# A change to a kernel

A Trainium2 kernel in Tile. Each change is traced through the code before it is run; then its result is given, and at the end why.

## The inputs

From the reference program:

~~~python
D_MODEL = 1024
BATCH = 1
SEQ = 512
DEPTH = 2
PLE_DIM = 256
EPS = 1e-6
MLA_HEADS = 4
MLA_Q_RANK = 384
MLA_KV_RANK = 256
MLA_NOPE = 128
MLA_ROPE = 64
MLA_V = 128
MLA_WIDTH = MLA_HEADS * MLA_V
ROPE_THETA = 10000.0
Q_BLOCK = 128
GLA_HEADS = 4
GLA_DK = 64
GLA_DV = 128
GLA_WIDTH = GLA_HEADS * GLA_DV
GLA_GATE_RANK = 16
GLA_TAU = 16.0
GLA_CHUNK = 64
D_MIX = MLA_WIDTH + GLA_WIDTH
IN_SPLITS = (
    MLA_Q_RANK,
    MLA_KV_RANK,
    MLA_ROPE,
    MLA_WIDTH,
    GLA_HEADS * GLA_DK,
    GLA_HEADS * GLA_DK,
    GLA_WIDTH,
    GLA_GATE_RANK,
    GLA_GATE_RANK,
    GLA_WIDTH,
)
D_IN = sum(IN_SPLITS)
HEAD_DIM = 64
N_ATTN_HEADS = 8
ATTN_WIDTH = N_ATTN_HEADS * HEAD_DIM
DILATED_PATTERNS = ((128, 1), (512, 4), (2048, 16))
NEG_INF = -1e30
N_DELTA_HEADS = 4
DELTA_DK = 128
DELTA_DV = 128
DELTA_K_WIDTH = N_DELTA_HEADS * DELTA_DK
DELTA_V_WIDTH = N_DELTA_HEADS * DELTA_DV
DELTA_CONV = 4
DELTA_CHUNK = 64
MIX_WIDTH = ATTN_WIDTH + DELTA_V_WIDTH
D_FF = 2816
def setup_inputs(seed=0):
    out = dict(first_inputs(seed))
    for name, value in second_inputs(seed + 1).items():
        if name != "x":
            out[name + "_2"] = value
    return out
def setup_inputs(seed=0):
    import zlib
    import numpy as np
    out = dict(_drawn_inputs(seed))
    spreads = {}
    factors = {'mla_q_norm': 8.0, 'mla_kv_norm': 8.0, 'ple_norm': 5.507, 'ffn_conv_b_2': 4.492}
    for name, (base, spread) in spreads.items():
        noise = np.random.default_rng([zlib.crc32(name.encode()), seed]).standard_normal(out[name].shape)
        drawn = base * np.exp(spread * noise) if base else spread * noise
        out[name] = __import__('jax').numpy.asarray(drawn.astype(out[name].dtype))
    for name, factor in factors.items():
        out[name] = (out[name] * factor).astype(out[name].dtype)
    return out
~~~

## The kernel

This version passes the check below. Parts that the changes do not touch are left out, as marked.

~~~python
from contextlib import ExitStack
import numpy as np
import concourse.bass as bass
import concourse.tile as tile
from concourse import mybir
F32 = mybir.dt.float32
F32R = mybir.dt.float32r
I32 = mybir.dt.int32
AF = mybir.ActivationFunctionType
ALU = mybir.AluOpType
AX = mybir.AxisListType
PSUM = bass.MemoryType.PSUM
DRAM = bass.MemoryType.DRAM
P = 128
SEQ = 512
NT = SEQ // P
D = 1024
KT = D // P
EPS = 1e-6
LAYERS = 2
D_FF = 2816
NPAIR = D_FF // P
NEG = -1e30
WR, WH, NRT = 2, 4, 4
# ... lines 25 to 29 left out
W_TOTAL = LAYERS * sum(W1_SIZES)
def shape_consts():
    r = np.arange(P)
    same = (r[:, None] // 64) == (r[None, :] // 64)
# ... lines 34 to 58 left out
    at, o = {}, 0
    for n, v in cst2.items():
        at[n] = (o, v.shape[1])
# ... lines 62 to 75 left out
N_GAIN = 13
# ... lines 77 to 80 left out
def body(ctx, tc, a, out, plan, n1=LAYERS, n2=LAYERS, dbg=None):
# ... lines 82 to 84 left out
    def pool(name, stack, bufs=1, **kw):
        return stack.enter_context(tc.tile_pool(name=name, bufs=bufs, reuse_waits="tile", **kw))
    acts = pool("acts", ctx)
    wts = pool("wts", ctx)
    ops = pool("ops", ctx)
    base = pool("base", ctx)
    wraw = pool("wraw", ctx)
    sml = pool("sml", ctx, bufs=4)
    wk = pool("wk", ctx, bufs=2)
    dr = ctx.enter_context(tc.tile_pool(name="dr", bufs=2, space=DRAM))
    psum = ctx.enter_context(tc.tile_pool(name="psum", bufs=1, space=PSUM))
    banks, turn = {}, {}
    def deal(**roles):
        banks.clear()
        banks.update(roles)
    def bank(role):
        b = banks[role]
        i = turn[role] = (turn.get(role, -1) + 1) % len(b)
        return psum.tile([P, 512], F32, tag=f"b{b[i]}", name=f"ps_{role}")
    deal(mm=(0, 1, 2, 3), tr=(4, 5, 6, 7))
    ident = base.tile([P, P], F32, name="ident")
    powm = base.tile([P, 4], F32, name="powm")
    nc.gpsimd.memset(powm, -0.5)
    ones = base.tile([P, 4], F32, name="ones")
# ... lines 109 to 111 left out
    def take(n, pick):
        o = off[0]
        off[0] += P * n
        plan.append((n, pick))
        with tc.high_priority(offset=lead[0]):
            raw = wraw.tile([P, 1024], F32, tag="wr", name="wr", bufs=WR)
            nc.sync.dma_start(raw[:, :n], a["w"][o:o + P * n].rearrange("(p n) -> p n", p=P))
            hi = wts.tile([P, 1024], F32R, tag="wh", name="wh", bufs=WH)
            lo = wts.tile([P, 1024], F32R, tag="wl", name="wl", bufs=WH)
            nc.scalar.copy(hi[:, :n], raw[:, :n])
            nc.vector.tensor_tensor(lo[:, :n], raw[:, :n], hi[:, :n].bitcast(F32), ALU.subtract)
        return hi, lo
    def take_n(name, l, cols, kts):
        c = len(cols)
        g = max(1, 1024 // c)
        res = []
        for i in range(0, len(kts), g):
            ks = kts[i:i + g]
            def pick(I, ks=ks):
                w = I[name][l][:, cols]
                return np.concatenate([w[k * P:(k + 1) * P] for k in ks], 1)
            hi, lo = take(c * len(ks), pick)
            for j in range(len(ks)):
                res.append((hi[:, j * c:(j + 1) * c], lo[:, j * c:(j + 1) * c]))
        return res
    def take_t(name, l, colsets, kt):
        def pick(I):
            w = I[name][l]
            return np.concatenate(
                [w[k * P:(k + 1) * P][:, c] for c in colsets for k in range(kt)], 1)
        hi, lo = take(P * kt * len(colsets), pick)
        res = []
        for i in range(len(colsets)):
            res.append([(hi[:, (i * kt + k) * P:(i * kt + k + 1) * P],
                         lo[:, (i * kt + k) * P:(i * kt + k + 1) * P]) for k in range(kt)])
        return res
    def mm3(ps, l, r, start, stop):
        nc.tensor.matmul(ps, l[0], r[0], start=start, stop=False)
        nc.tensor.matmul(ps, l[0], r[1], start=False, stop=False)
        nc.tensor.matmul(ps, l[1], r[0], start=False, stop=stop)
    def cut(pair, sl):
        return pair[0][:, sl], pair[1][:, sl]
    def tsl(t, n=P):
        return slice(t * n, (t + 1) * n)
    def v4(ap):
        return ap.rearrange("p (t c) -> p t c", t=NT)
    def mid(ap, n):
        return ap.unsqueeze(1).to_broadcast([ap.shape[0], n, ap.shape[1]])
    def end(ap, n):
        return ap.unsqueeze(2).to_broadcast([P, ap.shape[1], n])
    late = []
    def flush():
        with tc.high_priority(offset=0):
            while late:
                late.pop(0)()
    steps = []
    def later(n, fn):
        steps.append([n, fn])
    def tick():
        for s in steps:
            s[0] -= 1
        while True:
            due = [s for s in steps if s[0] <= 0]
            if not due:
                return
            steps.remove(due[0])
            due[0][1]()
    def settle():
        while steps:
            tick()
    def n_out(w, xk, c, evac, k_outer=False, then={}):
        nk = len(w)
        if k_outer:
            pss = [bank("mm") for _ in range(NT)]
            for k in range(nk):
                for t in range(NT):
                    mm3(pss[t][:, :c], cut(xk[k], tsl(t)), w[k], k == 0, k == nk - 1)
            for t in range(NT):
                evac(t, pss[t])
            return
        for t in range(NT):
            ps = bank("mm")
            for k in range(nk):
                mm3(ps[:, :c], cut(xk[k], tsl(t)), w[k], k == 0, k == nk - 1)
                tick()
            if late:
                late.pop(0)()
            evac(t, ps)
            if t in then:
                then[t]()
    def t_out(w, xk, evac):
        nk = len(w)
        ps = bank("mm")
        for k in range(nk):
            mm3(ps, w[k], xk[k], k == 0, k == nk - 1)
            tick()
        flush()
        evac(ps)
# ... lines 210 to 222 left out
    def t_out_halves(ws, xk):
        pss = [bank("mm") for _ in ws]
        for hf in range(2):
            sl = slice(hf * 256, hf * 256 + 256)
            for w, ps in zip(ws, pss):
                for k in range(len(w)):
                    mm3(ps[:, sl], w[k], cut(xk[k], sl), k == 0, k == len(w) - 1)
                flush()
        return pss
    def split(src, hi, lo):
        nc.scalar.copy(hi, src)
        nc.vector.tensor_tensor(lo, src, hi.bitcast(F32), ALU.subtract)
    def split_scaled(src, s, hi, lo):
        nc.scalar.activation(hi, src, AF.Copy, scale=s)
        nc.vector.scalar_tensor_tensor(lo, src, s, hi.bitcast(F32), ALU.mult, ALU.subtract)
    def flip(src, n=NT, role="tr", w=P):
        ps = bank(role)
        for j in range(n):
            nc.tensor.transpose(ps[:w, tsl(j)], src[:, tsl(j, w)], ident)
        return ps
    def rstd(ss, w, inv_n, pl=sml, bufs=4):
        r = pl.tile([P, 4], F32, tag="rstd", name="rstd", bufs=bufs)
        nc.gpsimd.tensor_scalar(r[:, :w], ss, inv_n, EPS, ALU.mult, ALU.add)
        r2 = sml.tile([P, 4], F32, tag="rstd2", name="rstd2")
        nc.gpsimd.tensor_tensor(r2[:, :w], r[:, :w], powm[:, :w], ALU.pow)
        return r2
    def sumsq(src, junk):
        ss = sml.tile([P, 1], F32, tag="ss", name="ss")
        nc.scalar.activation(junk, src, AF.Square, accum_out=ss)
        return ss
    H0, H1 = slice(0, 512), slice(512, 1024)
    def rstd2(halves, junk):
        ss = sml.tile([P, 2], F32, tag="ss2", name="ss2")
        r = sml.tile([P, 2], F32, tag="r2h", name="r2h")
        for i in range(2):
            nc.scalar.activation(junk[i], halves[i], AF.Square, accum_out=ss[:, i:i + 1])
            nc.gpsimd.tensor_scalar(r[:, i:i + 1], ss[:, i:i + 1], 1.0 / D, r[:, 0:1] if i else EPS, ALU.mult, ALU.add)
        r2 = sml.tile([P, 1], F32, tag="r2o", name="r2o")
        nc.gpsimd.tensor_tensor(r2, r[:, 1:2], powm[:, :1], ALU.pow)
        return r2
    def load_x(pl, src):
        x = pl.tile([P, NT, D], F32, name="x")
        for t in range(NT):
            nc.sync.dma_start(x[:, t], src[:, t])
        return x
    def gain_row(pl, i):
        g = pl.tile([P, D], F32, tag="gain", name="gain", bufs=2)
        nc.sync.dma_start(g, a["gain"][i:i + 1, :].partition_broadcast(P))
        return g
    def act_tiles():
        xh = [acts.tile([P, 4, SEQ], F32R, tag="xh", name="xh", bufs=2) for _ in range(2)]
        xl = [acts.tile([P, 4, SEQ], F32R, tag="xl", name="xl", bufs=2) for _ in range(2)]
        return xh, xl
    def op_tile(i, name, dt_=F32R):
        return ops.tile([P, 4, SEQ], dt_, tag=f"op{i}", name=name, bufs=2)
    def op_tiles():
        return [op_tile(0, "x2h") for _ in range(2)], [op_tile(1, "x2l") for _ in range(2)]
    def klist(xt):
        xh, xl = xt
        return [(xh[k // 4][:, k % 4], xl[k // 4][:, k % 4]) for k in range(KT)]
    def norm_t(halves, gain, t, xt, pl=wk, bufs=2, r=None):
        xn = [pl.tile([P, 512], F32, tag="xn", name="xn", bufs=bufs) for _ in range(2)]
        if r is None:
            r = rstd2(halves, xn)
        for h, sl in enumerate((H0, H1)):
            nc.vector.scalar_tensor_tensor(xn[h], halves[h], r, gain[:, sl], ALU.mult, ALU.mult)
        def flips():
            for h in range(2):
                ps = flip(xn[h])
                split(v4(ps), xt[0][h][:, :, tsl(t)], xt[1][h][:, :, tsl(t)])
        late.append(flips)
    def two(ap):
        return [ap[:, H0], ap[:, H1]]
    def tmp(n=512):
        return wk.tile([P, 512], F32, tag="th", name="th")[:, :n]
    def rope(src, cs, sn, dst):
        H = src.shape[1]
        t2 = tmp(H * 64).rearrange("p (h d) -> p h d", h=H)
        nc.vector.tensor_tensor(dst, src, mid(cs, H), ALU.mult)
        sv = src.rearrange("p h (s d) -> p h s d", s=2)
        for s in range(2):
            nc.vector.tensor_tensor(t2[:, :, tsl(s, 32)], sv[:, :, 1 - s], mid(sn[:, tsl(s, 32)], H), ALU.mult)
        nc.vector.tensor_tensor(dst, dst, t2, ALU.add)
    def silu2(src, dst, n):
        th = tmp(n)
        nc.scalar.activation(th, src, AF.Tanh, scale=0.5)
        nc.vector.scalar_tensor_tensor(dst, th, 1.0, src, ALU.add, ALU.mult)
    def heads(ap, h=4):
        return ap.rearrange("p (h d) -> p h d", h=h)
    def block1():
        with ExitStack() as c1:
            b1 = pool("b1", c1)
            CS = b1.tile([P, NT, 64], F32, name="CS")
            SN = b1.tile([P, NT, 64], F32, name="SN")
            cst1 = b1.tile([P, 96 + SEQ], F32, name="cst1")
            inv1, scan, diag2 = cst1[:, 0:32], cst1[:, 32:32 + SEQ], cst1[:, 32 + SEQ:96 + SEQ]
            icst1 = b1.tile([P, P], I32, name="icst1")
            amask = [b1.tile([P, NT, P], F32, name=f"amask{i}") for i in range(2)]
            xt = act_tiles()
            with ExitStack() as c0:
                p0 = pool("p0", c0)
                x = p0.tile([P, NT, D], F32, name="x")
# ... lines 325 to 327 left out
                xj = p0.tile([P, D], F32, name="xj")
                def norm0(t):
                    norm_t(two(x[:, t]), g, t, xt, p0, 2, rstd(sumsq(x[:, t], xj), 1, 1.0 / D, p0, 1)[:, 0:1])
# ... lines 331 to 343 left out
                posi = p0.tile([P, NT], I32, name="posi")
                nc.sync.dma_start(posi, a["pos"])
                posf = p0.tile([P, NT], F32, name="posf")
                nc.vector.tensor_copy(posf, posi)
                ang = p0.tile([P, NT, 32], F32, name="ang")
                kk = p0.tile([P, NT, 32], F32, name="kk")
                ki = p0.tile([P, NT, 32], I32, name="ki")
# ... lines 351 to 375 left out
    def rng1(i):
        return np.arange(o1[i], o1[i + 1])
    def first_w(l, kts=range(KT), before=()):
        return [*before, *take_n("w_in", l, np.concatenate([rng1(i) for i in (1, 2, 7, 8)]), kts)]
    def layer1(l, xt, xd, CS, SN, cst, pss):
# ... lines 381 to 383 left out
        with ExitStack() as cl:
# ... lines 385 to 387 left out
            par = pl.tile([P, 4], F32, name="par")
# ... lines 389 to 391 left out
            def gt(tag, n):
                return pc.tile([P, SEQ], F32, tag=tag, name=tag, bufs=n)
            def pair4(i, name):
                return [op_tile(i, name) for _ in range(2)]
            def pairs(hl):
                return [(hl[0][:, k], hl[1][:, k]) for k in range(4)]
            qn = pair4(0, "qn")
            cqh, cql = pair4(1, "cq")
            qr = pl.tile([P, 4, SEQ], F32R, name="qr")
            kr = [pl.tile([P, SEQ], F32R, name=f"kr{i}") for i in range(2)]
            early = pl.tile([P, 2048], F32, tag="vmh", name="early", bufs=1)
# ... lines 403 to 406 left out
            lgr = pl.tile([P, 1024], F32R, name="lgr")
# ... lines 408 to 410 left out
            gqk = pl.tile([P, 4, SEQ], F32, tag="gqk", name="gqk", bufs=1)
            gq, gk = (gqk[:, 0], gqk[:, 1]), (gqk[:, 2], gqk[:, 3])
            gv = pc.tile([P, NT, 512], F32, name="gv")
            sgg = pc.tile([P, NT, 512], F32, name="sgg")
            sga = pl.tile([P, 4, SEQ], F32, name="sga")
            F, B = slice(0, 64), slice(64, 128)
            yt = []
            nbias = pl.tile([P, 4], F32, name="nbias")
# ... lines 419 to 436 left out
            def gla_scale(h):
                b = gs[h]["b"]
                bv = b.rearrange("p (n c) -> p n c", c=64)
                ref = sml.tile([P, 3, 8], F32, tag="ref", name="ref", bufs=2)
# ... lines 441 to 446 left out
                dec = sml.tile([P, 8], F32, tag="dec", name="dec", bufs=3)
# ... lines 448 to 463 left out
            def gla_scores(h):
# ... lines 465 to 469 left out
                A = amask[h % 2]
# ... lines 471 to 478 left out
            def gla_state(h):
# ... lines 480 to 485 left out
                S = pc.tile([P, 8, P], F32, tag="S", name="S", bufs=1)
# ... lines 487 to 497 left out
            def gla_own(h):
                gs[h]["o"] = o = bank("og")
                for t in range(NT):
                    nc.tensor.matmul(o[:, tsl(t)], gs[h]["A"][:, t], gv[:, t, tsl(h)], start=t == 0, stop=False)
            def gla_past(h):
                o, qe, S = (gs[h][n] for n in ("o", "qe", "S"))
                for n in range(8):
                    nc.tensor.matmul(o[tsl(n % 2, 64), tsl(n // 2)], qe[:, tsl(n, 64)], S[:, n],
                                     start=False, stop=n >= 6)
            def gla_norm(h):
                o = gs[h]["o"]
                y = gt("y", 1)
                ss = sml.tile([P, 4], F32, tag="ss4", name="ss4")
                for t in range(NT):
                    nc.scalar.activation(y[:, tsl(t)], o[:, tsl(t)], AF.Square, accum_out=ss[:, t:t + 1])
                r = rstd(ss, 4, 1.0 / P)
                for t in range(NT):
                    nc.scalar.activation(y[:, tsl(t)], o[:, tsl(t)], AF.Copy, scale=r[:, t:t + 1])
                nc.vector.tensor_tensor(sgg[:, :, tsl(h)], v4(y), sgg[:, :, tsl(h)], ALU.mult)
            def gla_out(h):
                ps = bank("og")
                for t in range(NT):
                    nc.tensor.transpose(ps[:, tsl(t)], sgg[:, t, tsl(h)], ident)
                split(ps, yt[0][1][:, h], yt[1][1][:, h])
            ckh = pc.tile([P, 2, SEQ], F32R, name="ckh")
            ckl = pc.tile([P, 2, SEQ], F32R, name="ckl")
            def normed(ps, n, gain):
                x = tmp(n)
                r = rstd(sumsq(ps[:, :n], x), 1, 1.0 / n)
                nc.vector.scalar_tensor_tensor(x, ps[:, :n], r[:, 0:1], gain, ALU.mult, ALU.mult)
                return x
            def ev_q(t, ps):
                x = normed(ps, 384, q_gain)
                def flips():
                    pt = flip(x, 3)
                    split(heads(pt[:, :384], 3), cqh[:, 0:3, tsl(t)], cql[:, 0:3, tsl(t)])
                late.append(flips)
            def ev_kv(t, ps):
                x = normed(ps, 256, kv_gain)
                rp = sml.tile([P, 160], F32, tag="rp", name="rp", bufs=1)
# ... lines 538 to 556 left out
            def ev_gg(t, ps):
                silu2(ps, sgg[:, t], 512)
                nc.vector.scalar_tensor_tensor(heads(sgg[:, t]), heads(sgg[:, t]), 0.5, mid(o_gain, 4),
                                               ALU.mult, ALU.mult)
            def do_gqk(j):
                for dst, i, s in ((gq, 4, 0.125), (gk, 5, 1.0)):
                    w, = take_t("w_in", l, [rng(i)[tsl(j)]], KT)
                    t_out(w, xk, lambda ps, d=dst[j], s=s: nc.scalar.activation(d, ps, AF.Copy, scale=s))
            def do_ga(h):
                w, = take_t("w_in", l, [rng(3)[tsl(h)]], KT)
                t_out(w, xk, lambda ps: silu2(ps, sga[:, h], 512))
# ... lines 568 to 571 left out
            def do_qn(hp):
                ws = take_t("w_uq", l, [nope(2 * hp), nope(2 * hp + 1)], 3)
                for i, w in enumerate(ws):
                    t_out(w, cq, lambda ps, h=2 * hp + i: split_scaled(ps, qs, qn[0][:, h], qn[1][:, h]))
            def ev_qr(t, ps):
                both = tmp()
                src, rq = both[:, 0:256], both[:, 256:512]
                nc.scalar.activation(src, ps[:, :256], AF.Copy, scale=qs)
                rope(heads(src), CS[:, t], SN[:, t], heads(rq))
                pt = flip(rq, 4, w=64)
                nc.scalar.copy(qr[F, :, tsl(t)], v4(pt[F]))
                nc.vector.tensor_tensor(qr[B, :, tsl(t)], v4(pt[F]), qr[F, :, tsl(t)].bitcast(F32), ALU.subtract)
            kn = []
            def do_kn():
                kn.extend(pair4(1, "kn"))
                ws = take_t("w_ukv", l, [np.arange(h * 256, h * 256 + P) for h in range(4)], 2)
                for h, w in enumerate(ws):
                    t_out(w, ck, lambda ps, h=h: split(ps, kn[0][:, h], kn[1][:, h]))
            vm = []
            def do_vm():
                vm.append(pl.tile([P, NT, 512], F32R, tag="vmh", name="vmh", bufs=1))
                vm.append(pl.tile([P, NT, 512], F32R, tag="gqk", name="vml", bufs=1))
                n_out(take_n("w_ukv", l, np.concatenate([np.arange(h * 256 + P, h * 256 + 256) for h in range(4)]),
                             range(2)), ck, 512, lambda t, ps: split_scaled(ps, 0.5, vm[0][:, t], vm[1][:, t]))
# ... lines 596 to 636 left out
            def scores(h, hf):
                es = []
                for i in range(2):
# ... lines 640 to 644 left out
                    mx = sml.tile([P, 1], F32, tag="mx", name="mx")
                    nc.vector.tensor_reduce(mx, s, AX.X, ALU.max, negate=True)
                    e = pa.tile([P, 512], F32, tag="e", name="e", bufs=EB)
                    ls = sml.tile([P, 1], F32, tag="ls", name="ls")
# ... lines 649 to 653 left out
            def weigh(es):
                ph = pa.tile([P, NT, 256], F32R, tag="ph", name="ph", bufs=PB)
                pl_ = pa.tile([P, NT, 256], F32R, tag="pl", name="pl", bufs=PB)
                for b in range(2):
                    ps = bank("pt")
                    for j in range(2):
                        for i in range(2):
                            nc.tensor.transpose(ps[:, tsl(2 * j + i)], es[i][:, tsl(2 * b + j)], ident)
                    split(heads(ps, 2), ph[:, 2 * b:2 * b + 2], pl_[:, 2 * b:2 * b + 2])
                return ph, pl_
            def values(h, hf, pp):
                sl = slice(hf * 256, hf * 256 + 256)
                o = bank("o")[:, :256]
                for j in range(NT):
                    mm3(o, (vm[0][:, j, tsl(h)], vm[1][:, j, tsl(h)]), (pp[0][:, j], pp[1][:, j]), j == 0, j == NT - 1)
                y = pa.tile([P, 256], F32, tag="y", name="y", bufs=2)
                nc.vector.tensor_tensor(y, o, sga[:, h, sl], ALU.mult)
                split(y, yt[0][0][:, h, sl], yt[1][0][:, h, sl])
# ... lines 672 to 683 left out
        with ExitStack() as co:
# ... lines 685 to 692 left out
                def ev(t, ps, c=c):
                    xs = x[:, t, c * 512:c * 512 + 512]
                    nc.vector.tensor_tensor(xs, ps, xs, ALU.add)
                    if c == 1:
                        with tc.high_priority(offset=0):
                            norm_t(two(x[:, t]), g, t, x2)
# ... lines 699 to 701 left out
            pj = [po.tile([P, NT, 512], F32, name=f"pj{c}") for c in range(2)]
# ... lines 703 to 709 left out
            xn = dr.tile([P, NT, D], F32, tag="xd", name="xd")
            for c in range(2):
                w = take_n("w_ple_gate", l, np.arange(c * 512, c * 512 + 512), range(KT))
                def ev(t, ps, c=c):
# ... lines 714 to 718 left out
                    if c == 1:
                        with tc.high_priority(offset=150):
                            if last:
                                xn_ = [po.tile([P, 512], F32, tag="xn", name="xn", bufs=4) for _ in range(2)]
# ... lines 723 to 732 left out
    def rng2(i):
        return np.arange(o2[i], o2[i + 1])
    def z_w(l, j):
        two_ = [rng2(i)[2 * j:2 * j + 2] for i in (7, 8)]
        return take_n("w_in_2", l, np.concatenate([rng2(6)[j * 256:j * 256 + 256], *two_]), range(KT))
    def block2(xt, xd, pss):
        with ExitStack() as c2:
            b2 = pool("b2", c2)
            def rt():
                return b2.tile([P, SEQ], F32, tag="rt", name="rt", bufs=NRT)
            par = []
            row = []
            for l in range(LAYERS):
                p_ = b2.tile([P, PAR2], F32, name=f"par2_{l}")
                nc.sync.dma_start(p_, a["par2"][l])
                par.append(p_)
                r_ = b2.tile([P, ROW2], F32, name=f"row2_{l}")
                nc.sync.dma_start(r_, a["row2"][l:l + 1, :].partition_broadcast(P))
                row.append(r_)
            dA = [dr.tile([P, 4, 256], F32, name=f"dA{l}", bufs=1) for l in range(LAYERS)]
            dT = [[dr.tile([P, 4, 256], F32, name=f"dT{l}{i}", bufs=1) for i in range(2)] for l in range(LAYERS)]
            zt = tmp()
            nc.gpsimd.memset(zt, 0.0)
            for l in range(n2):
# ... lines 757 to 763 left out
    def mix2(l, rt, xt, par, row, dA, dT, pss):
# ... lines 765 to 767 left out
        with ExitStack() as cm:
            pm = pool(f"pm{l}", cm)
            deal(mm=(0, 1, 2), tr=(3,), d=(4, 5, 6, 7), pv=(4,), qv=(5,), dS=(6, 7), po=(3,),
                 s=(0, 1, 4), pt=(2, 5), o=(3,), mo=(6, 7))
            cst2 = pm.tile([P, CONSTS["cst2"].shape[1]], F32, name="cst2")
            nc.sync.dma_start(cst2, a["cst2"])
            def cc(n):
                return cst2[:, CST2[n][0]:CST2[n][0] + CST2[n][1]]
            def gt(tag, n):
                return pm.tile([P, SEQ], F32, tag=tag, name=tag, bufs=n)
            def dt():
                return gt("dt", 8)
            def s16(nm):
                return pm.tile([P, 4, NT], F32, name=nm)
            def f16(ap):
                return ap.rearrange("p h t -> p (h t)")
            F, B = slice(0, 64), slice(64, 128)
            HF = (F, B)
            def b64(ap):
                return ap.rearrange("p (n c) -> p n c", c=64)
            d_gain, a_log, dt_b = row[:, 0:128], row[:, 128:132], row[:, 132:136]
            half_w = pm.tile([P, 48], F32, name="half_w")
# ... lines 790 to 793 left out
            for j in range(2):
                def ev(t, ps, j=j):
                    zs, th = z[t][:, tsl(j, 256)], tmp(256)
                    hs = slice(2 * j, 2 * j + 2)
                    silu2(ps[:, :256], th if j else zs, 256)
# ... lines 799 to 817 left out
            nc.vector.tensor_scalar(beta, beta, 0.5, 0.5, ALU.mult, ALU.add)
            nc.vector.tensor_tensor(aa, aa, end(dt_b, NT), ALU.add)
            nc.scalar.activation(e1, aa, AF.Abs)
            nc.scalar.activation(e1, e1, AF.Exp, scale=-1.0)
# ... lines 822 to 824 left out
            ea = pm.tile([P, 4], F32, name="ea")
            nc.scalar.activation(ea, a_log, AF.Exp)
            nc.vector.tensor_scalar(ea, ea, -1.0, None, ALU.mult)
            nc.vector.tensor_tensor(graw, sp, end(ea, NT), ALU.mult)
            ngraw = s16("ngraw")
            nc.vector.tensor_scalar(ngraw, graw, -1.0, None, ALU.mult)
            decl = pm.tile([P, 4, NT, 2], F32, name="decl")
            kd, eg = s16("kd"), s16("eg")
            def decays():
                ps = bank("d")
                nc.tensor.matmul(ps[:, 0:16], cc("tri"), f16(graw), start=True, stop=True)
                nc.tensor.matmul(ps[:, 16:32], cc("same"), f16(graw), start=True, stop=True)
# ... lines 837 to 840 left out
                        nc.tensor.matmul(pd[:, hs, :, u ^ g], cc("same")[:, 64 * u:64 * u + 1].to_broadcast([P, P]),
                                         graw[:, hs], start=True, stop=True)
                nc.vector.tensor_copy(f16(eg), ps[:, 0:16])
                nc.vector.tensor_tensor(f16(kd), ps[:, 16:32], f16(eg), ALU.subtract)
                nc.scalar.activation(kd, kd, AF.Exp)
                nc.scalar.activation(eg, eg, AF.Exp)
                nc.scalar.activation(decl, pd, AF.Exp)
            later(6, decays)
            ordered = cm.enter_context(ExitStack())
            ordered.enter_context(tc.manual_schedule(engines={mybir.EngineType.PE}))
            def conv_silu(m, ps, dst):
                with tc.high_priority(offset=0):
                    conv_silu_(m, ps, dst)
            def chunks(ap):
                return ap.rearrange("p (t u c) -> p t u c", t=NT, u=2)
            def conv_silu_(m, ps, dst):
                acc = gt("cv", 5)
                nc.scalar.activation(acc, ps, AF.Copy, scale=half_w[:, 4 * m + 3:4 * m + 4])
                for j in range(1, 4):
                    nc.vector.scalar_tensor_tensor(acc[:, j:], ps[:, :SEQ - j], half_w[:, 4 * m + 3 - j:4 * m + 4 - j],
                                                   acc[:, j:], ALU.mult, ALU.add)
                th = tmp()
                nc.scalar.activation(th, acc, AF.Tanh)
                if m % 4 < 2:
                    nc.vector.scalar_tensor_tensor(dst, th, 1.0, acc, ALU.add, ALU.mult)
                else:
                    for u in range(2):
                        nc.vector.scalar_tensor_tensor(chunks(dst)[:, :, 1 - u], chunks(th)[:, :, u], 1.0,
                                                       chunks(acc)[:, :, u], ALU.add, ALU.mult)
            def dn(m, dst):
                w, = take_t("w_in_2", l, [o_[3] + np.arange(m * P, m * P + P)], KT)
                t_out(w, xk, lambda ps: conv_silu(m, ps, dst))
            low = {"A": 0, "qT": 0, "ET": 1, "kN": 1}
            def set4(tag, dt_=F32):
                if tag in low:
                    return op_tile(low[tag], tag, dt_)
                return pm.tile([P, 4, SEQ], dt_, tag=tag, name=tag, bufs=1)
            def rows(ap):
                return [ap[:, i] for i in range(4)]
            wT_, ET_, kN, qT = set4("A"), set4("ET"), rows(set4("kN")), rows(set4("qT"))
            nc.gpsimd.memset(ET_, 0.0)
            kT = rows(set4("kT"))
            EA = set4("lo")
            E, A = EA[:, 0:2], EA[:, 2:4]
            ssk, ssq = s16("ssk"), s16("ssq")
            sv, sa, sk = s16("sv"), s16("sa"), s16("sk")
            cq, cq2 = s16("cq"), s16("cq2")
            def k_rows(h):
                nc.scalar.copy(kN[h], flip(kT[h]))
                sq = tmp()
                for t in range(NT):
                    nc.scalar.activation(sq[:, tsl(t)], kN[h][:, tsl(t)], AF.Square, accum_out=ssk[:, h, t:t + 1])
                rk = rstd(ssk[:, h], 4, 1.0)
                nc.vector.tensor_tensor(sv[:, h], beta[:, h], rk[:, :4], ALU.mult)
                nc.vector.tensor_tensor(sa[:, h], sv[:, h], rk[:, :4], ALU.mult)
                nc.vector.tensor_tensor(sk[:, h], sa[:, h], eg[:, h], ALU.mult)
            def k_heads():
                for h in range(4):
                    dn(4 + h, kT[h])
                    later(10, lambda h=h: k_rows(h))
                    if h % 2:
                        later(2 if h == 1 else 1, lambda g=h // 2: log_decays(g))
                        later(11, lambda g=h // 2: k_scores(g))
            tri = cc("tri")
            dk = [None, None]
            def log_decays(g):
                M = bank("d")
# ... lines 908 to 918 left out
            def k_scores(g):
                G, d = bank("d"), dk[g]
                for i in range(8):
                    for p in HF:
                        kc = chunks(kT[2 * g + i // NT])[:, i % NT, HF.index(p)]
                        nc.tensor.matmul(G[p, tsl(i, 64)], kc, kc, start=True, stop=True)
                nc.vector.tensor_tensor(d, d, G, ALU.mult)
                nc.vector.tensor_tensor(b64(A[:, g]), b64(d), end(f16(sa[:, 2 * g:2 * g + 2]), 64), ALU.mult)
                nc.sync.dma_start(dA[:, 2 * g:2 * g + 2], A[:, g].rearrange("p (h c) -> p h c", h=2))
                if g:
                    invert()
            def diag(d, u):
                row_ = 4 * 256
                return bass.AP(d.tensor, d.offset + 16 * (u * row_ + u % 4), [[64, 16], [row_, 16], [1, 16]])
            def invert():
                LR = dt().rearrange("p (b r c) -> p b r c", b=2, r=16)
# ... lines 935 to 937 left out
                nc.sync.dma_start(Rb, a["eye16"])
                tmpb = tmp(256).rearrange("p (r c) -> p r c", r=16)
                for j in range(15):
                    n = 15 - j
# ... lines 942 to 950 left out
            def q_rows(h):
                ps = bank("d")[:, :256]
                for t in range(NT):
                    for u, p in enumerate(HF):
                        nc.tensor.matmul(ps[p, tsl(t, 64)], chunks(kT[h])[:, t, u], chunks(qT[h])[:, t, u],
                                         start=True, stop=True)
                for u, p in enumerate(HF):
                    nc.vector.tensor_tensor(chunks(ET_[p, h])[:, :, u], b64(ps[p]), b64(E[p, h // 2, tsl(h % 2, 256)]),
                                            ALU.mult)
                sq, ps = tmp(), flip(qT[h])
                for t in range(NT):
                    nc.scalar.activation(sq[:, tsl(t)], ps[:, tsl(t)], AF.Square, accum_out=ssq[:, h, t:t + 1])
                rq = rstd(ssq[:, h], 4, 1.0)
                nc.vector.tensor_scalar(cq[:, h], rq[:, :4], float(P ** -0.5), None, ALU.mult)
                nc.vector.tensor_tensor(cq2[:, h], cq[:, h], cq[:, h], ALU.mult)
            vs = rows(set4("vs"))
            aqT = pm.tile([P, 4, SEQ], F32, name="aqT")
            akT = pm.tile([P, 4, SEQ], F32, name="akT")
            av = pm.tile([P, NT, SEQ], F32, name="av")
            cs2 = gt("cs", 1)
            nc.sync.dma_start(cs2, a["rope"])
            cos, sin = v4(cs2[:, 0:256]), v4(cs2[:, 256:512])
            w_v = []
            def ev_a(dst, s):
                def ev(t, ps):
                    r = gt("cv", 5)
                    rope(heads(ps, 8), cos[:, t], sin[:, t], heads(r, 8))
                    def turned():
                        nc.scalar.activation(dst[:, :, tsl(t)], v4(flip(r)), AF.Copy, scale=s)
                        if dst is akT and t == NT - 1:
                            operands()
                    later(7, turned)
                return ev
            def v_rows(t, role="mm"):
                ps = bank(role)
                for k in range(KT):
                    mm3(ps, cut(xk[k], tsl(t)), w_v[k], k == 0, k == KT - 1)
                    tick()
                nc.scalar.copy(av[:, t], ps)
            def halves(f):
                ps = bank("d"), bank("d")
                for i in range(8):
                    for p, b in zip(HF, ps):
                        f(i, p, b)
                return tuple(zip(HF, ps))
            uN = []
            def merge_start():
                uN.append(pm.tile([P, NT, SEQ], F32, tag="kT", name="uN", bufs=1))
                for g in range(2):
                    merge(g, 46 + 2 * g)
            def merge(g, wait):
                T, TT = dt(), dt()
                for x, d in ((T, dT[0]), (TT, dT[1])):
                    nc.sync.dma_start(x.rearrange("p (h c) -> p h c", h=2), d[:, 2 * g:2 * g + 2])
                X, Tk = dt(), dt()
                As = Tk, A[:, g]
                for A_, m in zip(As, ("m16", "m32")):
                    nc.gpsimd.tensor_tensor(b64(A_), b64(A[:, g]), mid(cc(m), 8), ALU.mult)
                def left(A_):
                    for p, ps in halves(lambda i, p, b: nc.tensor.matmul(
                            b[p, tsl(i, 64)], A_[p, tsl(i, 64)], TT[p, tsl(i, 64)], start=True, stop=True)):
                        nc.scalar.copy(X[p], ps[p])
                def right():
                    for p, ps in halves(lambda i, p, b: nc.tensor.matmul(
                            b[p, tsl(i, 64)], T[p, tsl(i, 64)], X[p, tsl(i, 64)], start=True, stop=True)):
                        nc.vector.tensor_tensor(TT[p], TT[p], ps[p], ALU.subtract)
                def turn():
                    for j in range(2):
                        ps = bank("d")
                        for t in range(NT):
                            nc.tensor.transpose(ps[F, tsl(t)], TT[:, tsl(NT * j + t, 64)], ident)
                        for u, p in enumerate(HF):
                            nc.scalar.copy(b64(T[p, tsl(j, 256)]), chunks(ps[F])[:, :, u])
                def last():
                    right()
                    nc.vector.tensor_tensor(b64(Tk), b64(TT), end(f16(sk[:, 2 * g:2 * g + 2]), 64), ALU.mult)
                def values_():
                    for j in range(2):
                        h = 2 * g + j
                        ps = bank("d"), bank("d")
                        for t in range(NT):
                            for p, b in zip(HF, ps):
                                nc.tensor.matmul(b[p, tsl(t)], TT[p, tsl(NT * j + t, 64)], vs[h][p, tsl(t)],
                                                 start=True, stop=True)
                        for p, b in zip(HF, ps):
                            nc.scalar.copy(uN[0][p, :, tsl(h)], v4(b[p]))
                def keys():
                    for u, (p, ps) in enumerate(halves(lambda i, p, b: nc.tensor.matmul(
                            b[:, tsl(i, 64)], kN[2 * g + i // NT][p, tsl(i % NT)], Tk[p, tsl(i, 64)],
                            start=True, stop=True))):
                        for j in range(2):
                            nc.scalar.activation(chunks(wT_[:, 2 * g + j])[:, :, u], b64(ps[:, tsl(j, 256)]), AF.Copy,
                                                 scale=-1.0)
                    for h in (2 * g, 2 * g + 1):
                        nc.vector.tensor_tensor(v4(kN[h]), v4(kN[h]), end(kd[:, h], P), ALU.mult)
                    if g:
                        later(3, scan_start)
                for i, fn in enumerate((lambda: left(As[0]), right, turn, lambda: left(As[1]), last, values_, keys)):
                    later(wait + 4 * i, fn)
            order = [(g, 2 * g + j) for j in range(2) for g in range(2)]
            Ss, vns, qvs = [], [], []
            def state():
                Ss.append(pm.tile([P, 4, P], F32, tag="S", name="S", bufs=3))
                return Ss[-1]
            def scan_start():
                nc.gpsimd.memset(state(), 0.0)
                chunk(0)
            def chunk(n):
                t, u = n // 2, n % 2
                if u == 0:
                    vns.append(gt("vn", 3))
                    qvs.append(bank("qv"))
                vn, qv, pv, S = vns[t], qvs[t], bank("pv"), Ss[n]
                for g, h in order:
                    nc.tensor.matmul(pv[HF[u ^ g], tsl(h)], chunks(wT_[:, h])[:, t, u ^ g], S[:, h], start=True, stop=True)
                for g in range(2):
                    p, c = HF[u ^ g], tsl(g, 256)
                    nc.vector.tensor_tensor(vn[p, c], uN[0][p, t, c], pv[p, c], ALU.add)
                for g, h in order:
                    nc.tensor.matmul(qv[HF[u ^ g], tsl(h)], chunks(qT[h])[:, t, u ^ g], S[:, h], start=True, stop=True)
                if n < 7:
                    nc.gpsimd.tensor_tensor(state(), S, end(decl[:, :, t, u], P), ALU.mult)
                    later(2, lambda: update(n))
                else:
                    later(4, lambda: delta_norm(NT - 1))
                if u:
                    nc.vector.tensor_tensor(v4(uN[0][:, t]), v4(qv), end(eg[:, :, t], P), ALU.mult)
            def update(n):
                t, u = n // 2, n % 2
# ... lines 1080 to 1087 left out
                if u == 0 and t:
                    delta_norm(t - 1)
                later(3, lambda: chunk(n + 1))
            def delta_norm(t):
                oN = uN[0][:, t]
                po = bank("po")
                for h in range(4):
                    nc.tensor.matmul(po[:, tsl(h)], ET_[:, h, tsl(t)], vns[t][:, tsl(h)], start=True, stop=True)
                nc.vector.tensor_tensor(oN, oN, po, ALU.add)
                sq = dt()
                nc.scalar.activation(sq, oN, AF.Square)
                ss = sml.tile([P, 4], F32, tag="ss4", name="ss4")
                nc.vector.tensor_reduce(ss, v4(sq), AX.X, ALU.add)
                nc.vector.tensor_tensor(ss, ss, cq2[:, :, t], ALU.mult)
                r = rstd(ss, 4, 1.0 / P)
                r2 = sml.tile([P, 4], F32, tag="r2", name="r2")
                nc.vector.tensor_tensor(r2, r[:, :4], cq[:, :, t], ALU.mult)
                nc.vector.tensor_tensor(v4(oN), v4(oN), end(r2, P), ALU.mult)
                nc.vector.tensor_tensor(oN, oN, z[t], ALU.mult)
                if t == NT - 1:
                    operands()
            def delta_out(t):
                ps = flip(uN[0][:, t], role="mo")
                yh, yl = yt[0][1][:, :, tsl(t)], yt[1][1][:, :, tsl(t)]
                split(v4(ps)[:, 0:2], yh[:, 0:2], yl[:, 0:2])
                for i, o in (HF, HF[::-1]):
                    split(v4(ps)[:, 2:4, i], yh[:, 2:4, o], yl[:, 2:4, o])
            qs, ks = [], []
            ready = []
            def operands():
                ready.append(1)
                if len(ready) < 2:
                    return
                qs.extend([set4("A", F32R), set4("qT", F32R)])
                ks.extend([(set4("kN", F32R), set4("vs", F32R)), (set4("ET", F32R), set4("lo", F32R))])
                for own, oth, qx, (kx, lx) in ((F, B, qs[0], ks[0]), (B, F, qs[1], ks[1])):
                    nc.scalar.copy(kx[own], akT[own])
                    nc.sync.dma_start(kx[oth].bitcast(F32), kx[own].bitcast(F32))
                    nc.vector.tensor_tensor(lx[own], akT[own], kx[own].bitcast(F32), ALU.subtract)
                    nc.sync.dma_start(lx[oth].bitcast(F32), lx[own].bitcast(F32))
                    nc.scalar.copy(qx[own], aqT[own])
                    nc.vector.tensor_tensor(qx[oth], aqT[own], qx[own].bitcast(F32), ALU.subtract)
            yt = []
            k_heads()
            for h in range(4):
                dn(h, qT[h])
                later(10, lambda h=h: q_rows(h))
            for h in range(4):
                vT = gt("cv", 5)
                dn(8 + h, vT)
                later(10, lambda h=h, vT=vT: nc.vector.tensor_tensor(v4(vs[h]), v4(flip(vT)), end(sv[:, h], P), ALU.mult))
            lead[0] = 30
            n_out(take_n("w_in_2", l, rng(0), range(KT)), xk, 512, ev_a(aqT, 0.125))
            n_out(take_n("w_in_2", l, rng(1), range(KT)), xk, 512, ev_a(akT, 1.0))
            w_v.extend(take_n("w_in_2", l, rng(2), range(KT)))
            for t in range(2):
                v_rows(t)
# ... lines 1145 to 1152 left out
            def scores(qt, hs):
                with tc.high_priority(offset=0):
                    return scores_(qt, hs)
            def scores_(qt, hs):
# ... lines 1157 to 1160 left out
                for i, h in enumerate(hs):
# ... lines 1162 to 1165 left out
                    mx = sml.tile([P, 1], F32, tag="mx2", name="mx2", bufs=6)
                    sm = sml.tile([P, 1], F32, tag="sm2", name="sm2", bufs=6)
# ... lines 1168 to 1174 left out
            def weigh(qt, hs, e):
                n = (qt + 1) * P * len(hs)
                p_ = gt("cv", 5)
                nc.scalar.copy(p_[:, :n], flip(e, n // P, role="pt")[:, :n])
                return p_
            def values(qt, pair, o):
                c = qt + 1
                for j in range(c):
                    for h, p_, i in pair:
                        nc.tensor.matmul(o[tsl(h % 2, 64), tsl(h // 2)], av[:, j, tsl(h, 64)], p_[:, tsl(i * c + j)],
                                         start=j == 0, stop=j == qt)
            def finish(qt, o):
                split(v4(o), yt[0][0][:, :, tsl(qt)], yt[1][0][:, :, tsl(qt)])
            def project(t):
                ps = bank("mo")
                for k in range(KT):
                    mm3(ps, cut(klist(yt)[k], tsl(t)), wo[k], k == 0, k == KT - 1)
                nc.scalar.copy(mix0[t], ps)
# ... lines 1193 to 1198 left out
            IV = [2 + 2 * i for i in range(NT - 2)]
            IO = range(6, 6 + NT)
            for i in range(len(units) + D2):
# ... lines 1202 to 1213 left out
                if i - D2 >= 0:
                    qt, hs, end_ = units[i - D2]
                    pend.extend((h, st[i - D2], j) for j, h in enumerate(hs))
                    if len(pend) == 2:
                        if qt not in per:
                            per[qt] = bank("o")
                        values(qt, pend, per[qt])
# ... lines 1221 to 1229 left out
    PART = (14, 8)
    def ffn2(l, rt, xd, par, yk, mix0):
        with ExitStack() as cf:
# ... lines 1233 to 1238 left out
            xm = dr.tile([P, NT, D], F32, tag="xm", name="xm")
            def half():
                return pf.tile([P, 512], F32, tag="mt", name="mt", bufs=8)
            def add_norm(t, m, g, src, dst):
                xs = pf.tile([P, D], F32, tag="xs", name="xs", bufs=2)
                nc.sync.dma_start(xs, src[:, t])
                r = rstd2(m, [tmp(), tmp()])
                for h, sl in enumerate((H0, H1)):
                    nc.vector.tensor_tensor(m[h], m[h], g[:, sl], ALU.mult)
                for h, sl in enumerate((H0, H1)):
                    nc.vector.scalar_tensor_tensor(m[h], m[h], r, xs[:, sl], ALU.mult, ALU.add)
                    nc.sync.dma_start(dst[:, t, sl], m[h])
            def ev(t, ps):
                m = [mix0[t], half()]
                nc.scalar.copy(m[1], ps)
                with tc.high_priority(offset=80):
                    add_norm(t, m, g1, xd, xm)
                    norm_t(m, g2, t, x2)
# ... lines 1257 to 1260 left out
            def conv(m, ps):
                acc = rt()
                nc.scalar.activation(acc, ps, AF.Identity, scale=par[:, w0 + 3 * m + 2:w0 + 3 * m + 3],
                                     bias=par[:, b0 + m:b0 + m + 1])
                for j in (1, 2):
                    nc.vector.scalar_tensor_tensor(acc[:, j:], ps[:, :SEQ - j],
                                                   par[:, w0 + 3 * m + 2 - j:w0 + 3 * m + 3 - j], acc[:, j:],
                                                   ALU.mult, ALU.add)
                return acc
# ... lines 1270 to 1273 left out
            for part, npair in enumerate(PART):
                hid = klist(act_tiles()) if part == 0 else []
                while len(hid) < npair:
                    hid.append((pf.tile([P, SEQ], F32R, tag="hh", name="hh", bufs=8),
                                pf.tile([P, SEQ], F32R, tag="hl", name="hl", bufs=8)))
                def w_in(m):
                    return take_t("ffn_w_in_2", l, [np.arange(m * P, m * P + P)], KT)[0]
# ... lines 1281 to 1294 left out
                if part == 1:
                    g3 = gain_row(pf, 11 + l)
                    if not last:
                        xo = dr.tile([P, NT, D], F32, tag="xd", name="xd")
# ... lines 1299 to 1302 left out
                    def ev(t, ps, c=c, part=part):
                        if part == 0:
                            nc.scalar.copy(fp[t][c], ps)
                            return
                        nc.vector.tensor_tensor(fp[t][c], fp[t][c], ps, ALU.add)
                        if c == 1:
                            with tc.high_priority(offset=40):
                                add_norm(t, fp[t], g3, xm, out if last else xo)
                                if not last:
                                    norm_t(fp[t], g4, t, x3)
# ... lines 1313 to 1323 left out
GAINS = ["ln_mix", "ple_norm", "final_norm", "norm_pre_mix_2", "norm_post_mix_2", "norm_pre_ffn_2", "norm_post_ffn_2"]
# ... lines 1325 to 1346 left out
def weight_stream(plan, I):
    return np.concatenate([np.ascontiguousarray(pick(I)).reshape(-1) for _, pick in plan])
def kernel(**inputs):
    import concourse.bacc as _bacc
    from concourse.bass_utils import run_bass_kernel_spmd as _run
    I = {n: np.asarray(v) for n, v in inputs.items()}
    nc = _bacc.Bacc("TRN2", target_bir_lowering=False, num_devices=1, dynamic_dma_scratch_size=1024)
    arrays, args = {}, {}
    for name, v in host_arrays(I).items():
        arrays[f"in_{name}"] = v
        args[name] = nc.dram_tensor(f"in_{name}", v.shape, mybir.dt.from_np(v.dtype), kind="ExternalInput").ap()
    args["w"] = nc.dram_tensor("in_w", (W_TOTAL,), F32, kind="ExternalInput").ap()
    out = nc.dram_tensor("out_0", (P, NT, D), F32, kind="ExternalOutput").ap()
# ... lines 1360 to 1367 left out
~~~

## The check

Each version is built for the chip and then run in the instruction-level simulator with its race detector on. The run must end, and the outputs must be finite and agree with the reference within bounds. A version can fail by a data race, a semaphore race, a deadlock, NaN or inf, wrong values, a read of memory that it has not written, or a refusal by the build. The simulator fills memory that was never written with NaN and refuses most reads of bytes that still belong to an earlier tile. Tile gives a tile its slot at its first write; tiles of one tag take their slots in the order in which the code first writes them, while other ready work may be reordered; a deadlock over slots is found when the kernel is built.

## Change 1, to the kernel above

~~~diff
--- before.py
+++ after.py
@@ -845,7 +845,7 @@
                 nc.scalar.activation(kd, kd, AF.Exp)
                 nc.scalar.activation(eg, eg, AF.Exp)
                 nc.scalar.activation(decl, pd, AF.Exp)
-            later(6, decays)
+            later(16, decays)
             ordered = cm.enter_context(ExitStack())
             ordered.enter_context(tc.manual_schedule(engines={mybir.EngineType.PE}))
             def conv_silu(m, ps, dst):
@@ -957,7 +957,7 @@
                 for u, p in enumerate(HF):
                     nc.vector.tensor_tensor(chunks(ET_[p, h])[:, :, u], b64(ps[p]), b64(E[p, h // 2, tsl(h % 2, 256)]),
                                             ALU.mult)
-                sq, ps = tmp(), flip(qT[h])
+                sq, ps = tmp(), flip(qT[h], role="d")
                 for t in range(NT):
                     nc.scalar.activation(sq[:, tsl(t)], ps[:, tsl(t)], AF.Square, accum_out=ssq[:, h, t:t + 1])
                 rq = rstd(ssq[:, h], 4, 1.0)
@@ -995,9 +995,8 @@
                 return tuple(zip(HF, ps))
             uN = []
             def merge_start():
-                uN.append(pm.tile([P, NT, SEQ], F32, tag="kT", name="uN", bufs=1))
                 for g in range(2):
-                    merge(g, 46 + 2 * g)
+                    merge(g, 34 + 2 * g)
             def merge(g, wait):
                 T, TT = dt(), dt()
                 for x, d in ((T, dT[0]), (TT, dT[1])):
@@ -1025,6 +1024,8 @@
                     right()
                     nc.vector.tensor_tensor(b64(Tk), b64(TT), end(f16(sk[:, 2 * g:2 * g + 2]), 64), ALU.mult)
                 def values_():
+                    if not g:
+                        uN.append(pm.tile([P, NT, SEQ], F32, tag="kT", name="uN", bufs=1))
                     for j in range(2):
                         h = 2 * g + j
                         ps = bank("d"), bank("d")
@@ -1034,6 +1035,8 @@
                                                  start=True, stop=True)
                         for p, b in zip(HF, ps):
                             nc.scalar.copy(uN[0][p, :, tsl(h)], v4(b[p]))
+                    if g:
+                        later(3, scan_start)
                 def keys():
                     for u, (p, ps) in enumerate(halves(lambda i, p, b: nc.tensor.matmul(
                             b[:, tsl(i, 64)], kN[2 * g + i // NT][p, tsl(i % NT)], Tk[p, tsl(i, 64)],
@@ -1043,10 +1046,9 @@
                                                  scale=-1.0)
                     for h in (2 * g, 2 * g + 1):
                         nc.vector.tensor_tensor(v4(kN[h]), v4(kN[h]), end(kd[:, h], P), ALU.mult)
-                    if g:
-                        later(3, scan_start)
-                for i, fn in enumerate((lambda: left(As[0]), right, turn, lambda: left(As[1]), last, values_, keys)):
+                for i, fn in enumerate((lambda: left(As[0]), right, turn, lambda: left(As[1]), last, keys)):
                     later(wait + 4 * i, fn)
+                later(wait + 35, values_)
             order = [(g, 2 * g + j) for j in range(2) for g in range(2)]
             Ss, vns, qvs = [], [], []
             def state():
@@ -1130,12 +1132,12 @@
             yt = []
             k_heads()
             for h in range(4):
-                dn(h, qT[h])
-                later(10, lambda h=h: q_rows(h))
-            for h in range(4):
                 vT = gt("cv", 5)
                 dn(8 + h, vT)
-                later(10, lambda h=h, vT=vT: nc.vector.tensor_tensor(v4(vs[h]), v4(flip(vT)), end(sv[:, h], P), ALU.mult))
+                later(14, lambda h=h, vT=vT: nc.vector.tensor_tensor(v4(vs[h]), v4(flip(vT)), end(sv[:, h], P), ALU.mult))
+            for h in range(4):
+                dn(h, qT[h])
+                later(15, lambda h=h: q_rows(h))
             lead[0] = 30
             n_out(take_n("w_in_2", l, rng(0), range(KT)), xk, 512, ev_a(aqT, 0.125))
             n_out(take_n("w_in_2", l, rng(1), range(KT)), xk, 512, ev_a(akT, 1.0))
~~~

### Trace

1. The hunks in order.
 - (a) `later(6, decays)` becomes 16. It touches banks of role `d` and `eg`, `kd`, `decl`.
 - (b) `q_rows` flips `qT[h]` into role `d` (banks 4 to 7) instead of `tr` (bank 3).
 - (c) `merge_start` no longer makes `uN` (tag `kT`, one slot), and the wait goes from 46+2g to 34+2g.
 - (d) `values_` makes `uN` when g is 0, and starts the scan when g is 1.
 - (e) `keys` loses the scan start. The list now ends in `keys`, and `values_` is put at wait+35.
 - (f) The four v projections come before the four q ones. Their delays go from 10 to 14 (v) and from 10 to 15 (q).

2. Tick arithmetic. `tick()` runs once per k, so each `dn` is 8 ticks. Tick 0 is set at the start of `k_heads()`. A step added between projections after tick T with count n fires at T+n. A step added inside a firing step also counts from the next tick, because the decrement is already over. The K projections take ticks 1 to 32, v 33 to 64, q 65 to 96, the aqT `n_out` 97 to 128 and the akT one 129 to 160.

3. Hunk (a): does anything read `eg` before tick 16? `decays` fires at 16, inside the last k of `dn(5)`. `k_rows(0)` is added at 8 with 10, so it fires at 18 and reads `eg[:, h]` in `sk`. `log_decays(0)` is added at 16 with 2, so it also fires at 18. Its body is partly left out, but it still follows `decays`. `kd` is read in `keys` and `decl` in `chunk`, both far later. The first reader follows by two ticks.

4. K side, unchanged. `k_rows(1)` fires at 26, `k_scores(0)` at 27, `k_rows(2)` at 34, `log_decays(1)` at 33, `k_rows(3)` at 42 and `k_scores(1)` at 43. That last one calls `invert()`. The line that calls `merge_start` is left out. Tick 43 is the earliest it can run, and a later call only moves the merge later.

5. Hunk (f), v side. Each `vT` is read 14 ticks after its projection, at 54, 62, 70 and 78. Is `sv` there? `k_rows(3)`, the last writer, fires at 42. How many `cv` slots are live? At the evacuation of `dn(10)` (tick 56), `vT` 0 was flipped at 54. That leaves `vT` 1, `vT` 2 and one `acc`: three of five. The PE is under `manual_schedule`, so flip 0 precedes the last matmuls of `dn(10)` there, and the new `acc` cannot need a slot that a later PE instruction frees. For `dn(11)` at 64, flip 1 came at 62. The tag holds.

6. q side. `qT[0]` to `qT[3]` are written after 72, 80, 88 and 96, and `q_rows` fires at 87, 95, 103 and 111. It reads `kT`, `qT` and `E`, and writes `ET_`. `E` sits in tag `lo`, which is claimed again only in `operands()`, after both ready marks. The akT mark comes at 160+7=167. `ET_` and `cq2` are next read in `delta_norm(0)`, which runs after the second chunk pair starts.

7. Merge steps with wait 34 and 36. For g=0: left 77, right 81, turn 85, left 89, last 93, keys 97, values 43+34+35=112. For g=1: 79, 83, 87, 91, 95, 99 and 114. `scan_start` fires at 117. The old figures were values at 109 and 111, keys at 113 and 115, and scan at 118.

8. Does `keys` depend on `values_`? `keys` reads `Tk`, written in `last()`, and `kN`, and it writes `wT_` and the scaled `kN`. `values_` reads `TT` and `vs` and writes `uN`. No buffer is shared with a write. `TT` is not changed after `last`, so 19 ticks more of life leave its data intact. The raw `kN` was consumed by `k_rows` up to 42 and by the matmuls in `keys` itself, before its scaling. The swap of order is harmless.

9. Tag `kT` has one slot, so does `uN` claim it while `kT` still has readers? The last reader is `q_rows(3)` at 111, and the first writer of `uN` is the copy in `values_` for g=0 at 112. The gap is one tick, and it is ordered by `s[0] <= 0` on different ticks. If `merge_start` came later, the gap would grow. PE order puts the reads of `kT` ahead of the matmuls feeding `uN`, so the slot wait has no cycle. g=1 at 114 uses the `uN[0]` appended at 112, and `chunk(0)` at 117 finds all four heads written: `values_` for g covers h=2g and 2g+1, both halves of p.

10. Banks: b5 is held by `qv` from `chunk(0)` to `chunk(1)`, with PE in program order. A `d` tile issued between them on b5 would wait for a matmul behind it. Which `d` users are left at 117? `q_rows` ends at 111, `values_` at 112 and 114, `keys` at 99, and `decays` and the scores are long gone. None of the printed `d` users falls at or after 117.

11. Hunk (b) closely: `ps` in `q_rows` is one `d` bank, then `flip(..., role="d")` takes the next. The first `ps` is read by VectorE before the name is rebound in trace order. Four transposes of 128 columns fill one 512-column fp32 bank, which the `[P, 512]` tile holds. TensorE writing PSUM and ScalarE reading it are allowed accesses. The PSUM page of the Trainium skill asks that engines be kept apart per bank; here each bank is its own tile, and Tile orders its accesses.

12. Tag `op0` has two slots. `qT` is first written at 72 and `wT_` (tag `A`) at 97. The order was also qT then A before. An earlier holder read on PE up to `v_rows` would have blocked the old first write at 113 too, ahead of the old scan. The printed steps between 97 and 113 are projections of this phase, which read `xk` and weights only, and `keys`, `q_rows`, `turned` and `values_`, which read no tile of that tag but `qT`. `xk` is read until the `v_rows`, so it cannot be in that tag.

13. Tag `dt`, eight slots: T, TT, X, Tk for two groups fill it. The `sq` of `delta_norm` follows the scan, when T and X were freed by 95. `invert` and `log_decays` are partly left out, but the use of `dt` by either precedes the first writes of X at 77 and 79 in trace order. `As[1]`, `A[:, g]`, is last read at 91.

14. Scan inputs: `qT` is complete after 96, `wT_` at 99, `decl` at 16, `uN` at 114. The chain of five ticks per chunk is the old one moved by one tick, `chunk(7)` at 152 and `delta_norm(3)` at 156. `turned` still makes the akT mark at 167, so `operands()` comes after both, and its claims on `A`, `qT`, `kN`, `vs`, `ET` and `lo` follow the scan.

15. Weights: `take` appends to `plan` in call order and `weight_stream` packs in that order, so the swap of q and v carries its data along. The total is unchanged.

16. Weighing. The riskiest access is the first write of `uN` over `kT`, one tick after `q_rows(3)`; `later(wait + 35, values_)` against `later(15, ...)` closes it, 112 against 111. The b5 hold is second, clear by three ticks. No printed line leads to a failure, and the delays look fitted to these edges. The forecast is that the version passes, with a remainder of doubt for the omitted lines of `invert`, `update` and the code after the `v_rows`.

Verdict before the run: it passes the check (chance of passing: 87 in 100).

### Result

The version passed the check. It also gave the right result on a Trainium2 chip.

## Why change 1 passed

A near version deadlocked:

~~~text
DeadlockException: Deadlock detected!
Tile cs_8623 (needed by I-8624, InstDMACopy from kernel.py::1150) is waiting for a slot of tag 'cs' (without tag= or offset=, a tile's tag is its name) of pool 'pm0' (bufs=1); all of that tag's slots are held by cs_6759.
Tile wh_8253 (needed by I-8255, InstTensorCopy from kernel.py::121) is waiting for a slot of tag 'wh' (without tag= or offset=, a tile's tag is its name) of pool 'wts' (bufs=4); all of that tag's slots are held by wh_7757, wh_7763, wh_7769, wh_7775.
Tile uN_7234 (needed by I-7793, InstTensorCopy from kernel.py::1036) is waiting for a slot of tag 'kT' of pool 'pm0' (bufs=1); all of that tag's slots are held by kT_6746.
[cut]
~~~

From that version to this one:

~~~diff
--- before.py
+++ after.py
@@ -996,5 +996,4 @@
             uN = []
             def merge_start():
-                uN.append(pm.tile([P, NT, SEQ], F32, tag="kT", name="uN", bufs=1))
                 for g in range(2):
                     merge(g, 34 + 2 * g)
@@ -1026,4 +1025,6 @@
                     nc.vector.tensor_tensor(b64(Tk), b64(TT), end(f16(sk[:, 2 * g:2 * g + 2]), 64), ALU.mult)
                 def values_():
+                    if not g:
+                        uN.append(pm.tile([P, NT, SEQ], F32, tag="kT", name="uN", bufs=1))
                     for j in range(2):
                         h = 2 * g + j
@@ -1035,4 +1036,6 @@
                         for p, b in zip(HF, ps):
                             nc.scalar.copy(uN[0][p, :, tsl(h)], v4(b[p]))
+                    if g:
+                        later(3, scan_start)
                 def keys():
                     for u, (p, ps) in enumerate(halves(lambda i, p, b: nc.tensor.matmul(
@@ -1044,8 +1047,7 @@
                     for h in (2 * g, 2 * g + 1):
                         nc.vector.tensor_tensor(v4(kN[h]), v4(kN[h]), end(kd[:, h], P), ALU.mult)
-                    if g:
-                        later(3, scan_start)
-                for i, fn in enumerate((lambda: left(As[0]), right, turn, lambda: left(As[1]), last, values_, keys)):
+                for i, fn in enumerate((lambda: left(As[0]), right, turn, lambda: left(As[1]), last, keys)):
                     later(wait + 4 * i, fn)
+                later(wait + 35, values_)
             order = [(g, 2 * g + j) for j in range(2) for g in range(2)]
             Ss, vns, qvs = [], [], []
@@ -1136,5 +1138,5 @@
             for h in range(4):
                 dn(h, qT[h])
-                later(17, lambda h=h: q_rows(h))
+                later(15, lambda h=h: q_rows(h))
             lead[0] = 30
             n_out(take_n("w_in_2", l, rng(0), range(KT)), xk, 512, ev_a(aqT, 0.125))
~~~

The tightest place is tag `kT`, one slot, shared by the `kT` rows and `uN`. `q_rows` reads `kT[h]` on the PE; `values_` first writes `uN` through `nc.scalar.copy(uN[0][p, :, tsl(h)], v4(b[p]))`. By the code's ticks, with `merge_start` at 43 at the earliest (its call is not printed), `later(15, ...)` puts the last `q_rows` at 111 and `later(wait + 35, values_)` puts the first write at 112.

The near version ran `values_` sixth in the list, at 43 + 34 + 20 = 97, while `later(17, ...)` gave `q_rows` at 89, 97, 105 and 113. At 97 `values_` comes first, since its step was added earlier. Three `q_rows` then stood behind it on a PE held in program order by `tc.manual_schedule`.

The message names this: `uN_7234`, needed by I-7793, waits for tag `kT`, held by `kT_6746`. By the printed code `values_` for g=0 also fills the four `d` banks, two for each of two heads, and they wait for its copies, so the next `q_rows` could not get one; the cut message does not show it. The `wh` and `cs` waits are likely later stalls.

The deciding rule is from the code, and the message confirms the slot wait: under that fixed order, where the readers need banks that the stalled write holds, the first write into a one-slot tag must follow the last reader of its old holder. The near version gave no program.

The trace in hindsight. The forecast was right. Step 9 decided it: 112 against 111 on tag `kT`, with PE order keeping the readers ahead of the matmuls that feed `uN`. One sentence in step 13 is false: the `sq` of `delta_norm` does not follow the scan, since `update(2)` already calls `delta_norm(0)` at 129 and `chunk(7)` is at 152; its point stands, because T and X are last read at 95. The recounted figures hold: keys at 97 and 99, values at 112 and 114, scan at 117, the akT mark at 167. Step 4 takes tick 43 for `merge_start`, whose call is left out, but rightly notes that a later call only widens the gap. Step 12 infers the home of `xk` without its printed definition, and step 13 leans on left-out parts of `invert` and `log_decays`. The pass, on the chip too, settles these doubts for this version.

To carry over. When a change moves delayed steps under a fixed PE order, count the tick of the last reader of each one-slot tag and of the next tile's first write; where the readers need banks that the stalled write holds, the write must come after, and the reader's delay counts as much as the writer's.
